# A change to a kernel

A Trainium2 kernel in Tile. Each change is traced through the code before it is run; then its result is given, and at the end why.

## The inputs

From the reference program:

~~~python
D_MODEL = 1024
BATCH = 1
SEQ = 512
DEPTH = 2
CHUNK = 64
Q_BLOCK = 128
N_MIXERS = 2
SB_HEADS = 16
SB_HEAD_DIM = D_MODEL // SB_HEADS
DIFF_HEADS = 8
DIFF_HEAD_DIM = D_MODEL // (2 * DIFF_HEADS)
DIFF_V_DIM = 2 * DIFF_HEAD_DIM
ROPE_THETA = 500000.0
ROT_DIM = DIFF_HEAD_DIM // 4
D_FF = -(-8 * D_MODEL // (3 * 256)) * 256
EPS = 1e-6
NEG_INF = -1e30
N_SB = (DEPTH + 1) // 2
N_DIFF = DEPTH // 2
kernel_name = 'hybrid_stickbreak_diffattn_swiglu'
_drawn_inputs = setup_inputs
def setup_inputs(seed: int = 0) -> dict:
    key = jax.random.key(seed)
    ks = jax.random.split(key, 16)
    f32 = jnp.float32
    d_attn = 3 * D_MODEL
    def normal(k, shape, scale):
        return jax.random.normal(k, shape, dtype=f32) * scale
    def gain(k, shape):
        return 1.0 + 0.02 * jax.random.normal(k, shape, dtype=f32)
    x = jax.random.normal(ks[0], (BATCH, SEQ, D_MODEL), dtype=f32)
    start = jax.random.randint(ks[1], (BATCH, 1), 0, 4096, dtype=jnp.int32)
    positions = start + jnp.arange(SEQ, dtype=jnp.int32)[None, :]
    return {
        'x': x,
        'positions': positions,
        'attn_norm': gain(ks[2], (DEPTH, D_MODEL)),
        'w_in': normal(ks[3], (DEPTH, D_MODEL, d_attn), D_MODEL ** -0.5),
        'w_out': normal(ks[4], (DEPTH, D_MODEL, D_MODEL), D_MODEL ** -0.5),
        'q_norm': gain(ks[5], (N_DIFF, DIFF_HEAD_DIM)),
        'k_norm': gain(ks[6], (N_DIFF, DIFF_HEAD_DIM)),
        'lambda_q1': normal(ks[7], (N_DIFF, DIFF_HEAD_DIM), 0.1),
        'lambda_k1': normal(ks[8], (N_DIFF, DIFF_HEAD_DIM), 0.1),
        'lambda_q2': normal(ks[9], (N_DIFF, DIFF_HEAD_DIM), 0.1),
        'lambda_k2': normal(ks[10], (N_DIFF, DIFF_HEAD_DIM), 0.1),
        'sub_norm': gain(ks[11], (N_DIFF, DIFF_V_DIM)),
        'ffn_norm': gain(ks[12], (DEPTH, D_MODEL)),
        'w_gate': normal(ks[13], (DEPTH, D_MODEL, D_FF), D_MODEL ** -0.5),
        'w_up': normal(ks[14], (DEPTH, D_MODEL, D_FF), D_MODEL ** -0.5),
        'w_down': normal(ks[15], (DEPTH, D_FF, D_MODEL), D_FF ** -0.5),
    }
def setup_inputs(seed=0):
    import zlib
    import numpy as np
    out = dict(_drawn_inputs(seed))
    spreads = {}
    factors = {'q_norm': 5.429,
     'k_norm': 5.455,
     'lambda_k1': 24.984,
     'lambda_q2': 28.878,
     'lambda_k2': 42.193,
     'sub_norm': 24.566,
     'ffn_norm': 2.99,
     'lambda_q1': 8.0}
    for name, (base, spread) in spreads.items():
        noise = np.random.default_rng([zlib.crc32(name.encode()), seed]).standard_normal(out[name].shape)
        drawn = base * np.exp(spread * noise) if base else spread * noise
        out[name] = __import__('jax').numpy.asarray(drawn.astype(out[name].dtype))
    for name, factor in factors.items():
        out[name] = (out[name] * factor).astype(out[name].dtype)
    return out
~~~

## The kernel

This version passes the check below.

~~~python
import math
from contextlib import ExitStack
import concourse.bass as bass
import concourse.tile as tile
from concourse import mybir
from concourse.masks import make_identity
from concourse._compat import with_exitstack
F32 = mybir.dt.float32
F32R = mybir.dt.float32r
BF16 = mybir.dt.bfloat16
I32 = mybir.dt.int32
AF = mybir.ActivationFunctionType
ALU = mybir.AluOpType
AX = mybir.AxisListType
PSUM = bass.MemoryType.PSUM
P = 128
S = 512
D = 1024
DFF = 2816
KT = D // P
TT = S // P
EPS = 1e-6
NEG = -1e30
LAM_INIT = 0.8 - 0.6 * math.exp(-0.3)
ROPE_THETA = 500000.0
ROT = 16
RSQRT_MAGIC = float(0x5F3759DF)
TCK = dict(schedule_with_timeline_sim=True)
HP = 28
THIRDS = ((0, 8), (8, 8), (16, 6))
TWO_PI_A = 6.28125
TWO_PI_B = 2029.0 / 2.0**20
TWO_PI_C = 2.0 * math.pi - TWO_PI_A - TWO_PI_B
@with_exitstack
def trunk(
    ctx: ExitStack,
    tc: tile.TileContext,
    xT: bass.AP,
    pos: bass.AP,
    g_attn: bass.AP,
    g_ffn: bass.AP,
    wqk0: bass.AP,
    wv0: bass.AP,
    wqk1: bass.AP,
    wv1: bass.AP,
    wo: bass.AP,
    wgu: bass.AP,
    wd0: bass.AP,
    wd1: bass.AP,
    wd2: bass.AP,
    q_norm: bass.AP,
    k_norm: bass.AP,
    lq1: bass.AP,
    lk1: bass.AP,
    lq2: bass.AP,
    lk2: bass.AP,
    sub_norm: bass.AP,
    outT: bass.AP,
):
    nc = tc.nc
    V, A, G, T = nc.vector, nc.scalar, nc.gpsimd, nc.tensor
    const = ctx.enter_context(tc.tile_pool(name="const", bufs=1))
    xp = ctx.enter_context(tc.tile_pool(name="xp", bufs=1))
    hp = ctx.enter_context(tc.tile_pool(name="hp", bufs=HP))
    wp = ctx.enter_context(tc.tile_pool(name="wp", bufs=3))
    tmp = ctx.enter_context(tc.tile_pool(name="tmp", bufs=4))
    sm = ctx.enter_context(tc.tile_pool(name="sm", bufs=4))
    mm = ctx.enter_context(tc.tile_pool(name="mm", bufs=2, space=PSUM))
    x = [xp.tile([P, S], F32, name=f"x{i}") for i in range(KT)]
    ga = const.tile([P, 2 * KT], F32, name="ga")
    gf = const.tile([P, 2 * KT], F32, name="gf")
    nc.scalar.dma_start(out=ga, in_=g_attn)
    nc.sync.dma_start(out=x[0], in_=xT[0])
    ident = const.tile([P, P], F32, name="ident")
    make_identity(nc, ident)
    identb = const.tile([P, P], BF16, name="identb")
    V.tensor_copy(identb, ident)
    ones = const.tile([P, P], F32, name="ones")
    V.memset(ones, 1.0)
    mask_sb = const.tile([P, P], BF16, name="mask_sb")
    V.memset(mask_sb, 0.0)
    G.affine_select(
        out=mask_sb,
        in_=mask_sb,
        pattern=[[-1, P]],
        compare_op=ALU.is_gt,
        fill=NEG,
        base=0,
        channel_multiplier=1,
    )
    mask_ch = const.tile([P, P], BF16, name="mask_ch")
    V.memset(mask_ch, 0.0)
    V.memset(mask_ch[0:64, 64:128], NEG)
    def wload(ap, cols=1024, eng=V):
        raw = wp.tile([P, 1024], F32, tag="raw", name="wraw")
        hi = wp.tile([P, 1024], F32R, tag="hi", name="whi")
        lo = wp.tile([P, 1024], F32R, tag="lo", name="wlo")
        nc.sync.dma_start(out=raw[:, :cols], in_=ap)
        A.activation(hi[:, :cols], raw[:, :cols], AF.Copy)
        eng.tensor_tensor(
            lo[:, :cols], raw[:, :cols], hi.bitcast(F32)[:, :cols], op=ALU.subtract
        )
        return hi, lo
    turn = [0]
    def wload_mix(ap):
        turn[0] += 1
        return wload(ap, eng=G if turn[0] % 3 == 0 else V)
    def rsqrt(v, n):
        u = sm.tile([P, 16], F32, tag="rs_u", name="rs_u")[:, :n]
        t = sm.tile([P, 16], F32, tag="rs_t", name="rs_t")[:, :n]
        V.tensor_scalar(
            u.bitcast(I32), v.bitcast(I32), -0.5, RSQRT_MAGIC, op0=ALU.mult, op1=ALU.add
        )
        for _ in range(3):
            V.scalar_tensor_tensor(t, u, -0.5, u, op0=ALU.mult, op1=ALU.mult)
            V.tensor_tensor(t, t, v, op=ALU.mult)
            V.scalar_tensor_tensor(u, t, 1.5, u, op0=ALU.add, op1=ALU.mult)
        return u
    class Norm:
        def __init__(self, g, off, want_bc):
            self.g, self.off = g, off
            self.want_bc, self.done = want_bc, False
            self.h = []
            self.s = tmp.tile([P, S], F32, tag="ssum", bufs=1, name="ssum")
        def scaled(self, i):
            gc = self.g[:, self.off + i : self.off + i + 1]
            hi = hp.tile([P, S], F32R, tag="t", name="hhi")
            lo = hp.tile([P, S], F32R, tag="t", name="hlo")
            A.activation(hi, x[i], AF.Copy, scale=gc)
            V.scalar_tensor_tensor(
                lo, x[i], gc, hi.bitcast(F32), op0=ALU.mult, op1=ALU.subtract
            )
            self.h.append((hi, lo))
        def square(self, i, eng=None):
            sq = self.s if i == 0 else tmp.tile([P, S], F32, tag="tmp", name="sq")
            if eng is None:
                A.activation(sq, x[i], AF.Square)
            else:
                eng.tensor_tensor(sq, x[i], x[i], op=ALU.mult)
            if i > 0:
                V.tensor_tensor(self.s, self.s, sq, op=ALU.add)
        def tile_done(self, i):
            self.scaled(i)
            self.square(i)
        def finish(self):
            if self.done:
                return
            self.done = True
            bc = self.want_bc
            ps = mm.tile([P, S], F32, tag="mm", name="ps_ss")
            for t in range(TT):
                T.matmul(
                    ps[:, t : t + 1],
                    self.s[:, t * P : (t + 1) * P],
                    ones[:, 0:1],
                    start=True,
                    stop=True,
                )
            v = sm.tile([P, 16], F32, tag="rs_v", name="rs_v")[:, :TT]
            V.tensor_scalar(v, ps[:, :TT], 1.0 / D, EPS, op0=ALU.mult, op1=ALU.add)
            u = rsqrt(v, TT)
            self.rstd = const.tile([P, TT], F32, tag=f"rstd_{self.off}_{self.g is gf}", name="rstd")
            V.tensor_copy(self.rstd, u)
            if bc:
                dg = tmp.tile([P, S], F32, tag="tmp", name="dg")
                V.tensor_tensor(
                    dg.rearrange("p (t q) -> p t q", t=TT),
                    ident.unsqueeze(1).to_broadcast([P, TT, P]),
                    self.rstd.unsqueeze(2).to_broadcast([P, TT, P]),
                    op=ALU.mult,
                )
                pb = mm.tile([P, S], F32, tag="mm", name="ps_bc")
                T.matmul(pb, ones, dg, start=True, stop=True)
                self.bc = tmp.tile([P, S], F32, tag="rbc", bufs=1, name="rbc")
                A.activation(self.bc, pb, AF.Copy)
    def mm3(ps, lh, rh, first, last):
        T.matmul(ps, lh[0], rh[0], start=first, stop=False)
        T.matmul(ps, lh[0], rh[1], start=False, stop=False)
        T.matmul(ps, lh[1], rh[0], start=False, stop=last)
    def gemm_t(ps, w, h, n=KT):
        for k in range(n):
            c = slice(k * P, (k + 1) * P)
            mm3(ps, (w[0][:, c], w[1][:, c]), h[k], k == 0, k == n - 1)
    def gemm_nat(unit_aps, h, evac, pre=None):
        ws = [wload_mix(ap) for ap in unit_aps]
        for t in range(TT):
            ts_ = slice(t * P, (t + 1) * P)
            ps = mm.tile([P, S], F32, tag="mm", name="ps_nat")[:, :256]
            for k in range(KT):
                w = ws[k // 4]
                c = slice((k % 4) * 256, (k % 4 + 1) * 256)
                mm3(
                    ps,
                    (h[k][0][:, ts_], h[k][1][:, ts_]),
                    (w[0][:, c], w[1][:, c]),
                    k == 0,
                    k == KT - 1,
                )
            if pre is not None and t == 0:
                pre()
            evac(t, ps)
    def out_proj(layer, half, og, hook=None, alt=None):
        for g in range(4):
            w = wload_mix(wo[layer, half, g])
            for mi in range(2):
                m = g * 2 + mi
                if alt is not None and m % 2 == 1:
                    ps = alt.tile([P, S], F32, tag="sc", name="ps_o")
                else:
                    ps = mm.tile([P, S], F32, tag="mm", name="ps_o")
                for kk in range(4):
                    c = slice(kk * 256 + mi * P, kk * 256 + (mi + 1) * P)
                    mm3(ps, (w[0][:, c], w[1][:, c]), og[kk], kk == 0, kk == 3)
                V.tensor_tensor(x[m], x[m], ps, op=ALU.add)
                if hook is not None:
                    hook(m)
    def stack_q(pool, src):
        q2 = pool.tile([P, 2, S], F32R, tag="q2", name="q2")
        for e in range(2):
            r = slice(e * 64, e * 64 + 64)
            o = slice(64 - e * 64, 128 - e * 64)
            A.activation(q2[r, e], src[r], AF.Copy)
            V.tensor_tensor(q2[o, e], src[r], q2.bitcast(F32)[r, e], op=ALU.subtract)
        return q2
    def stack_k(pool, src):
        k2 = pool.tile([P, 2, 2, S], F32R, tag="k2", name="k2")
        for e in range(2):
            r = slice(e * 64, e * 64 + 64)
            o = slice(64 - e * 64, 128 - e * 64)
            A.activation(k2[r, 0, e], src[r], AF.Copy)
            V.tensor_tensor(
                k2[r, 1, e], src[r], k2.bitcast(F32)[r, 0, e], op=ALU.subtract
            )
            G.dma_start(out=k2[o, :, e], in_=k2[r, :, e])
        return k2
    def scores(ps, q2, k2, e, qt, mask):
        n = max(2, qt + 1) * P
        qs = slice(qt * P, (qt + 1) * P)
        T.matmul(ps[:, :n], q2[:, e, qs], k2[:, 0, e, :n], start=True, stop=False)
        T.matmul(ps[:, qs], identb, mask, start=False, stop=False)
        T.matmul(ps[:, :n], q2[:, e, qs], k2[:, 1, e, :n], start=False, stop=True)
    def wt_group(tpp, wts, g, w0, w1):
        tiles = [(0, None)] if g == 0 else [(1, (0, 1)), (2, None)]
        for idx, kts in tiles:
            hi, lo = wts[idx]
            tp = tpp.tile([P, S], F32, tag="tp", name="tp")
            if kts is None:
                kt = 2 * g
                c0, c1 = slice(kt * P, (kt + 1) * P), slice((kt + 1) * P, (kt + 2) * P)
                T.transpose(tp[:, 128:256], w1[:, c1], ident)
                T.transpose(tp[:, 256:384], w0[:, c0], ident)
                T.transpose(tp[:, 384:512], w1[:, c0], ident)
                r = slice(128, 512)
            else:
                for kt in kts:
                    c = slice(kt * P, (kt + 1) * P)
                    T.transpose(tp[:, kt * 256 : kt * 256 + 128], w0[:, c], ident)
                    T.transpose(tp[:, kt * 256 + 128 : kt * 256 + 256], w1[:, c], ident)
                r = slice(0, 512)
            A.activation(hi[:, r], tp[:, r], AF.Copy)
            V.tensor_tensor(lo[:, r], tp[:, r], hi.bitcast(F32)[:, r], op=ALU.subtract)
    def wt_chunks(wts, g):
        out = []
        for kt in range(2 * g + 2):
            if kt // 2 == g:
                hi, lo = wts[0 if g == 0 else 2]
                c = slice(256, 512) if kt % 2 == 0 else slice(0, 256)
            else:
                hi, lo = wts[1]
                c = slice(kt * 256, kt * 256 + 256)
            out.append((kt, hi[:, c], lo[:, c]))
        return out
    def make_wts(pool):
        wts = []
        for i in range(3):
            hi = pool.tile([P, S], F32R, name=f"wt_hi{i}", bufs=1)
            lo = pool.tile([P, S], F32R, name=f"wt_lo{i}", bufs=1)
            if i != 1:
                V.memset(hi.bitcast(F32)[:, 0:128], 0.0)
                V.memset(lo.bitcast(F32)[:, 0:128], 0.0)
            wts.append((hi, lo))
        return wts
    def stick_layer(norm, nxt, first):
        h = norm.h
        with ExitStack() as st:
            vp = st.enter_context(tc.tile_pool(name="vp0", bufs=2))
            sp = st.enter_context(tc.tile_pool(name="sp0", bufs=2))
            at = st.enter_context(tc.tile_pool(name="at0", bufs=2))
            wtp = st.enter_context(tc.tile_pool(name="wt0", bufs=1))
            scp = st.enter_context(tc.tile_pool(name="sc0", bufs=3, space=PSUM))
            tpp = st.enter_context(tc.tile_pool(name="tp0", bufs=2, space=PSUM))
            avp = st.enter_context(tc.tile_pool(name="av0", bufs=1, space=PSUM))
            wts = make_wts(wtp)
            def v_chunk(c):
                v = vp.tile([P, TT, 4, P], F32R, tag="v", name="v0")
                def evac(t, ps):
                    rs = norm.rstd[:, t : t + 1]
                    src = ps.rearrange("p (h d) -> p h d", d=64)
                    A.activation(v[:, t, :, 0:64], src, AF.Copy, scale=rs)
                    V.scalar_tensor_tensor(
                        v[:, t, :, 64:128],
                        src,
                        rs,
                        v.bitcast(F32)[:, t, :, 0:64],
                        op0=ALU.mult,
                        op1=ALU.subtract,
                    )
                gemm_nat([wv0[c, j] for j in range(2)], h, evac, norm.finish)
                return v
            def q_stack(p):
                ps = mm.tile([P, S], F32, tag="mm", name="ps_q")
                gemm_t(ps, first.pop() if first else wload_mix(wqk0[p]), h)
                return stack_q(sp, ps)
            def k_stack(p):
                ps = mm.tile([P, S], F32, tag="mm", name="ps_k")
                gemm_t(ps, wload_mix(wqk0[8 + p]), h)
                t32 = tmp.tile([P, S], F32, tag="tmp", name="k32")
                V.tensor_tensor(t32, ps, norm.bc, op=ALU.mult)
                return stack_k(sp, t32)
            q2 = q_stack(0)
            norm.finish()
            k2 = k_stack(0)
            rp = sm.tile([P, TT], F32, tag="rp", bufs=1, name="rp")
            rn = sm.tile([P, TT], F32, tag="rn", bufs=1, name="rn")
            V.tensor_scalar_mul(rp, norm.rstd, 0.125)
            V.tensor_scalar_mul(rn, norm.rstd, -0.125)
            def weights(q2, k2, e, qt):
                n = (qt + 1) * P
                ps = scp.tile([P, S], F32, tag="sc", name="sc")
                scores(ps, q2, k2, e, qt, mask_sb)
                keep = at.tile([P, S], F32, tag="keep", name="keep")
                w = at.tile([P, S], F32, tag="w", bufs=4, name="w")
                c = slice(qt, qt + 1)
                A.activation(keep[:, :n], ps[:, :n], AF.Sigmoid, scale=rn[:, c])
                A.activation(w[:, :n], ps[:, :n], AF.Sigmoid, scale=rp[:, c])
                qq = at.tile([P, S], F32, tag="qq", name="qq")
                V.tensor_tensor_scan(
                    qq[:, :n][:, ::-1],
                    keep[:, :n][:, ::-1],
                    ones[:, 0:1].to_broadcast([P, n]),
                    1.0,
                    ALU.mult,
                    ALU.mult,
                )
                eng = G if qt % 2 == 1 else V
                eng.tensor_tensor(w[:, : n - 1], w[:, : n - 1], qq[:, 1:n], op=ALU.mult)
                return w
            def attend(hd, g, q2, k2, v, av):
                e = hd % 2
                w0 = weights(q2, k2, e, 2 * g)
                w1 = weights(q2, k2, e, 2 * g + 1)
                wt_group(tpp, wts, g, w0, w1)
                ch = wt_chunks(wts, g)
                o = av[:, g * 256 : g * 256 + 256]
                for i, (kt, hi, lo) in enumerate(ch):
                    l = v[:, kt, hd % 4]
                    T.matmul(o, l, hi, start=i == 0, stop=False)
                    T.matmul(o, l, lo, start=False, stop=i == len(ch) - 1)
            def av_done(e, av, o32):
                r = slice(e * 64, e * 64 + 64)
                t = tmp.tile([P, S], F32, tag="tmp", name="avt")
                A.activation(t[0:64], av[64:128], AF.Copy)
                V.tensor_tensor(o32[r], av[0:64], t[0:64], op=ALU.add)
            v = v_chunk(0)
            og = []
            for p in range(8):
                o32 = at.tile([P, S], F32, tag="o32", name="o32")
                av = avp.tile([P, S], F32, tag="av", name="av")
                attend(2 * p, 0, q2, k2, v, av)
                if p < 7:
                    q2n = q_stack(p + 1)
                attend(2 * p, 1, q2, k2, v, av)
                av_done(0, av, o32)
                if p < 7:
                    k2n = k_stack(p + 1)
                av = avp.tile([P, S], F32, tag="av", name="av")
                attend(2 * p + 1, 0, q2, k2, v, av)
                if p % 2 == 1 and p < 7:
                    vn = v_chunk(p // 2 + 1)
                else:
                    vn = v
                attend(2 * p + 1, 1, q2, k2, v, av)
                av_done(1, av, o32)
                hi = hp.tile([P, S], F32R, tag="t", name="ohi")
                lo = hp.tile([P, S], F32R, tag="t", name="olo")
                A.activation(hi, o32, AF.Copy)
                V.tensor_tensor(lo, o32, hi.bitcast(F32), op=ALU.subtract)
                og.append((hi, lo))
                q2, k2, v = q2n, k2n, vn
                if p == 6:
                    out_proj(0, 0, og[0:4])
            out_proj(0, 1, og[4:8], nxt.tile_done, scp)
    def ffn(layer, norm, hook):
        h = norm.h
        with ExitStack() as st:
            ap_ = st.enter_context(tc.tile_pool(name=f"ffa{layer}", bufs=24))
            ft = st.enter_context(tc.tile_pool(name=f"fft{layer}", bufs=3))
            fm = st.enter_context(tc.tile_pool(name=f"ffm{layer}", bufs=6, space=PSUM))
            for j, (f0, nf) in enumerate(THIRDS):
                a = []
                for f in range(f0, f0 + nf):
                    wg = wload(wgu[layer, 0, f])
                    pg = fm.tile([P, S], F32, tag="fm", name="ps_g")
                    gemm_t(pg, wg, h)
                    wu = wload(wgu[layer, 1, f])
                    pu = fm.tile([P, S], F32, tag="fm", name="ps_u")
                    gemm_t(pu, wu, h)
                    norm.finish()
                    g32 = ft.tile([P, S], F32, tag="g32", name="g32")
                    V.tensor_tensor(g32, pg, norm.bc, op=ALU.mult)
                    A.activation(g32, g32, AF.Silu)
                    u32 = ft.tile([P, S], F32, tag="u32", name="u32")
                    V.tensor_tensor(u32, pu, norm.bc, op=ALU.mult)
                    V.tensor_tensor(u32, u32, g32, op=ALU.mult)
                    hi = ap_.tile([P, S], F32R, tag="a", name="ahi")
                    lo = ap_.tile([P, S], F32R, tag="a", name="alo")
                    A.activation(hi, u32, AF.Copy)
                    V.tensor_tensor(lo, u32, hi.bitcast(F32), op=ALU.subtract)
                    a.append((hi, lo))
                wd = (wd0, wd1, wd2)[j]
                for m in range(KT):
                    w = wload(wd[layer, m], nf * P)
                    ps = fm.tile([P, S], F32, tag="fm", name="ps_d")
                    gemm_t(ps, w, a, nf)
                    V.tensor_tensor(x[m], x[m], ps, op=ALU.add)
                    if j == 2:
                        hook(m)
    cos = const.tile([P, TT, 8], F32, name="cos")
    sin = const.tile([P, TT, 8], F32, name="sin")
    gq = const.tile([P, 64], F32, name="gq")
    gk = const.tile([P, 64], F32, name="gk")
    gs = const.tile([P, 1], F32, name="gs")
    nlam = const.tile([P, 1], F32, name="nlam")
    phi = const.tile([P, 1], F32, name="phi")
    eps_phi = const.tile([P, 1], F32, name="eps_phi")
    thr = const.tile([P, 1], F32, name="thr")
    def setup_diff():
        with tc.tile_pool(name="setup", bufs=1) as sp:
            pi = sp.tile([P, TT], I32, name="pi")
            nc.sync.dma_start(out=pi, in_=pos)
            nc.sync.dma_start(out=gq, in_=q_norm.partition_broadcast(P))
            nc.sync.dma_start(out=gk, in_=k_norm.partition_broadcast(P))
            nc.sync.dma_start(out=gs, in_=sub_norm)
            V.tensor_scalar_mul(gq, gq, 0.125)
            V.tensor_tensor(gq[:, ROT:], gq[:, ROT:], gk[:, ROT:], op=ALU.mult)
            V.tensor_scalar_mul(gs, gs, 1.0 - LAM_INIT)
            es = []
            for i, (a, b) in enumerate(((lq1, lk1), (lq2, lk2))):
                ta = sp.tile([P, 64], F32, name=f"la{i}")
                tb = sp.tile([P, 64], F32, name=f"lb{i}")
                nc.sync.dma_start(out=ta, in_=a.partition_broadcast(P))
                nc.sync.dma_start(out=tb, in_=b.partition_broadcast(P))
                V.tensor_tensor(ta, ta, tb, op=ALU.mult)
                s = sp.tile([P, 1], F32, name=f"ls{i}")
                V.reduce_sum(s, ta, axis=AX.X)
                A.activation(s, s, AF.Exp)
                es.append(s)
            V.tensor_tensor(nlam, es[1], es[0], op=ALU.subtract)
            V.tensor_scalar_add(nlam, nlam, -LAM_INIT)
            V.tensor_scalar_mul(phi, nlam, -1.0)
            V.tensor_tensor(phi, phi, nlam, op=ALU.max)
            V.tensor_scalar_add(phi, phi, 1.0)
            V.reciprocal(phi, phi)
            V.tensor_scalar(eps_phi, phi, phi, EPS, op0=ALU.mult, op1=ALU.mult)
            V.tensor_scalar(thr, phi, 2.0**64, 1.8e19, op0=ALU.mult, op1=ALU.min)
            V.tensor_tensor(thr, thr, thr, op=ALU.mult)
            pf = sp.tile([P, TT], F32, name="pf")
            V.tensor_copy(pf, pi)
            r = sp.tile([P, TT, 8], F32, name="r")
            for j in range(8):
                f = float(
                    __import__("numpy").float32(ROPE_THETA ** (-(2.0 * j) / ROT))
                )
                V.tensor_scalar_mul(r[:, :, j], pf, f)
            k = sp.tile([P, TT, 8], F32, name="k")
            kh = sp.tile([P, TT, 8], F32, name="kh")
            def rnd(out, src, mul, magic):
                V.tensor_scalar(out, src, mul, magic, op0=ALU.mult, op1=ALU.add)
                V.tensor_scalar_add(out, out, -magic)
            def sub(kk, c):
                V.scalar_tensor_tensor(r, kk, -c, r, op0=ALU.mult, op1=ALU.add)
            m1 = 1.5 * 2.0**23
            for _ in range(2):
                rnd(k, r, 1.0 / (2.0 * math.pi), m1)
                rnd(kh, k, 1.0, m1 * 2.0**11)
                V.tensor_tensor(k, k, kh, op=ALU.subtract)
                sub(kh, TWO_PI_A)
                sub(kh, TWO_PI_B)
                sub(k, TWO_PI_A)
                sub(k, TWO_PI_B)
                sub(kh, TWO_PI_C)
                sub(k, TWO_PI_C)
            pi32 = 3.1415925
            V.tensor_scalar(r, r, -pi32, pi32, op0=ALU.max, op1=ALU.min)
            A.activation(sin, r, AF.Sin)
            A.activation(r, r, AF.Abs)
            V.tensor_scalar(r, r, -1.0, 0.5 * math.pi, op0=ALU.mult, op1=ALU.add)
            A.activation(cos, r, AF.Sin)
    def diff_layer(norm, nxt):
        h = norm.h
        with ExitStack() as st:
            vp = st.enter_context(tc.tile_pool(name="vp1", bufs=2))
            sp = st.enter_context(tc.tile_pool(name="sp1", bufs=2))
            qp = st.enter_context(tc.tile_pool(name="qp1", bufs=3))
            at = st.enter_context(tc.tile_pool(name="at1", bufs=2))
            wtp = st.enter_context(tc.tile_pool(name="wt1", bufs=1))
            scp = st.enter_context(tc.tile_pool(name="sc1", bufs=3, space=PSUM))
            tpp = st.enter_context(tc.tile_pool(name="tp1", bufs=2, space=PSUM))
            avp = st.enter_context(tc.tile_pool(name="av1", bufs=1, space=PSUM))
            wts = make_wts(wtp)
            def v_chunk(c):
                vh = vp.tile([P, TT, 256], F32R, tag="vh", name="v1h")
                vl = vp.tile([P, TT, 256], F32R, tag="vl", name="v1l")
                def evac(t, ps):
                    rs = norm.rstd[:, t : t + 1]
                    A.activation(vh[:, t], ps, AF.Copy, scale=rs)
                    V.scalar_tensor_tensor(
                        vl[:, t],
                        ps,
                        rs,
                        vh.bitcast(F32)[:, t],
                        op0=ALU.mult,
                        op1=ALU.subtract,
                    )
                gemm_nat([wv1[c, j] for j in range(2)], h, evac, norm.finish)
                return vh, vl
            def qk_chunk(c, which):
                t_ = qp.tile([P, TT, 256], F32, tag="qk", name="qk_nat")
                ss = sm.tile([P, 16], F32, tag="rs_v", name="qk_ss")
                def evac(t, ps):
                    A.activation(t_[:, t], ps, AF.Copy, scale=norm.rstd[:, t : t + 1])
                    if t % 2 == 1:
                        sq = tmp.tile([P, S], F32, tag="tmp", name="qk_sq")
                        A.activation(
                            sq.rearrange("p (t d) -> p t d", t=2),
                            t_[:, t - 1 : t + 1],
                            AF.Square,
                        )
                        V.reduce_sum(
                            ss[:, (t - 1) * 4 : (t + 1) * 4],
                            sq.rearrange("p (g d) -> p g d", d=64),
                            axis=AX.X,
                        )
                gemm_nat([wqk1[which * 4 + c, j] for j in range(2)], h, evac, norm.finish)
                V.tensor_scalar(ss, ss, 1.0 / 64, EPS, op0=ALU.mult, op1=ALU.add)
                u = rsqrt(ss, 16)
                f3 = t_.rearrange("p t (g d) -> p (t g) d", d=64)
                V.tensor_tensor(
                    f3, f3, u.unsqueeze(2).to_broadcast([P, 16, 64]), op=ALU.mult
                )
                g_ = gq if which == 0 else gk[:, :ROT]
                fg = f3 if which == 0 else f3[:, :, :ROT]
                G.tensor_tensor(
                    fg, fg, g_.unsqueeze(1).to_broadcast(list(fg.shape)), op=ALU.mult
                )
                f4 = t_.rearrange("p t (g d) -> p t g d", d=64)
                x1, x2 = f4[:, :, :, 0:8], f4[:, :, :, 8:16]
                cb = cos.unsqueeze(2).to_broadcast([P, TT, 4, 8])
                sb = sin.unsqueeze(2).to_broadcast([P, TT, 4, 8])
                m = [
                    sm.tile([P, TT, 4, 8], F32, tag=f"rope{i}", bufs=1, name=f"rope{i}")
                    for i in range(4)
                ]
                G.tensor_tensor(m[0], x1, cb, op=ALU.mult)
                G.tensor_tensor(m[1], x2, sb, op=ALU.mult)
                G.tensor_tensor(m[2], x2, cb, op=ALU.mult)
                G.tensor_tensor(m[3], x1, sb, op=ALU.mult)
                G.tensor_tensor(x1, m[0], m[1], op=ALU.subtract)
                G.tensor_tensor(x2, m[2], m[3], op=ALU.add)
                return t_
            def head_stacks(qn, kn, hh):
                out = []
                for src, stack in ((qn, stack_q), (kn, stack_k)):
                    tp = tpp.tile([P, S], F32, tag="tp", name="tqk")
                    for t in range(TT):
                        T.transpose(
                            tp[:, t * P : (t + 1) * P],
                            src[:, t, hh * P : (hh + 1) * P],
                            ident,
                        )
                    out.append(stack(sp, tp))
                return out
            def weights(q2, k2, qt):
                n = (qt + 1) * P
                nm = sm.tile([P, 2], F32, tag="nm", name="nm")
                ss = sm.tile([P, 2], F32, tag="s12", name="s12")
                e1 = at.tile([P, S], F32, tag="e1", bufs=4, name="e1")
                e2 = at.tile([P, S], F32, tag="e2", name="e2")
                for e, o in ((0, e1), (1, e2)):
                    ps = scp.tile([P, S], F32, tag="sc", name="sc")
                    scores(ps, q2, k2, e, qt, mask_ch)
                    V.reduce_max(nm[:, e : e + 1], ps[:, :n], axis=AX.X, negate=True)
                    A.activation(
                        o[:, :n],
                        ps[:, :n],
                        AF.Exp,
                        bias=nm[:, e : e + 1],
                        accum_out=ss[:, e : e + 1],
                    )
                c = sm.tile([P, 2], F32, tag="c", name="c")
                V.reciprocal(c, ss)
                G.tensor_tensor(
                    e1[:, :n], e1[:, :n], c[:, 0:1].to_broadcast([P, n]), op=ALU.mult
                )
                V.tensor_tensor(c[:, 1:2], c[:, 1:2], nlam, op=ALU.mult)
                V.scalar_tensor_tensor(
                    e1[:, :n], e2[:, :n], c[:, 1:2], e1[:, :n], op0=ALU.mult, op1=ALU.add
                )
                return e1
            def attend(hh, g, q2, k2, v, av):
                w0 = weights(q2, k2, 2 * g)
                w1 = weights(q2, k2, 2 * g + 1)
                wt_group(tpp, wts, g, w0, w1)
                ch = wt_chunks(wts, g)
                o = av[:, g * 256 : g * 256 + 256]
                hs = slice(hh * P, (hh + 1) * P)
                for i, (kt, hi, lo) in enumerate(ch):
                    mm3(
                        o,
                        (v[0][:, kt, hs], v[1][:, kt, hs]),
                        (hi, lo),
                        i == 0,
                        i == len(ch) - 1,
                    )
            def head_out(av):
                ot = tmp.tile([P, S], F32, tag="tmp", name="ot")
                A.activation(ot, av, AF.Copy, scale=phi)
                tp = tpp.tile([P, S], F32, tag="tp", name="tn")
                for t in range(TT):
                    c = slice(t * P, (t + 1) * P)
                    T.transpose(tp[:, c], ot[:, c], ident)
                sq = tmp.tile([P, S], F32, tag="tmp", name="osq")
                A.activation(sq, tp, AF.Square)
                v = sm.tile([P, 16], F32, tag="rs_v", name="o_ss")[:, :TT]
                V.reduce_sum(v, sq.rearrange("p (t d) -> p t d", d=P), axis=AX.X)
                fin = sm.tile([P, TT], F32, tag="fin", name="fin")
                V.tensor_scalar(fin, v, thr, None, op0=ALU.is_lt)
                V.tensor_scalar(v, v, 1.0 / P, eps_phi, op0=ALU.mult, op1=ALU.add)
                u = rsqrt(v, TT)
                V.tensor_tensor(u, u, fin, op=ALU.mult)
                on = tmp.tile([P, S], F32, tag="tmp", name="on")
                V.tensor_tensor(
                    on.rearrange("p (t d) -> p t d", d=P),
                    tp.rearrange("p (t d) -> p t d", d=P),
                    u.unsqueeze(2).to_broadcast([P, TT, P]),
                    op=ALU.mult,
                )
                tb = tpp.tile([P, S], F32, tag="tp", name="tb")
                for t in range(TT):
                    c = slice(t * P, (t + 1) * P)
                    T.transpose(tb[:, c], on[:, c], ident)
                hi = hp.tile([P, S], F32R, tag="t", name="ohi")
                lo = hp.tile([P, S], F32R, tag="t", name="olo")
                A.activation(hi, tb, AF.Copy, scale=gs)
                V.scalar_tensor_tensor(
                    lo, tb, gs, hi.bitcast(F32), op0=ALU.mult, op1=ALU.subtract
                )
                return hi, lo
            qn, kn = qk_chunk(0, 0), qk_chunk(0, 1)
            st_next = head_stacks(qn, kn, 0)
            v = vn = v_chunk(0)
            og = []
            for hd in range(8):
                hh = hd % 2
                q2, k2 = st_next
                if hh == 0:
                    st_next = head_stacks(qn, kn, 1)
                av = avp.tile([P, S], F32, tag="av", name="av")
                attend(hh, 0, q2, k2, v, av)
                if hh == 0 and hd < 6:
                    qn = qk_chunk(hd // 2 + 1, 0)
                    kn = qk_chunk(hd // 2 + 1, 1)
                if hh == 1 and hd < 7:
                    st_next = head_stacks(qn, kn, 0)
                attend(hh, 1, q2, k2, v, av)
                if hh == 1 and hd < 7:
                    vn = v_chunk(hd // 2 + 1)
                if hd == 7:
                    out_proj(1, 0, og[0:4])
                og.append(head_out(av))
                v = vn
            out_proj(1, 1, og[4:8], nxt.tile_done, scp)
    def store(m):
        nc.sync.dma_start(out=outT[m], in_=x[m])
    n0 = Norm(ga, 0, True)
    first = [wload(wqk0[0])]
    for i in range(1, KT):
        nc.sync.dma_start(out=x[i], in_=xT[i])
    nc.sync.dma_start(out=gf, in_=g_ffn)
    for i in range(KT):
        n0.scaled(i)
    for i in range(KT):
        n0.square(i, G)
    n1 = Norm(gf, 0, True)
    stick_layer(n0, n1, first)
    setup_diff()
    n2 = Norm(ga, KT, False)
    ffn(0, n1, n2.tile_done)
    n3 = Norm(gf, KT, True)
    diff_layer(n2, n3)
    ffn(1, n3, store)
_OUT = ("outT", (KT, P, S))
def _layout(i):
    import numpy as np
    c = np.ascontiguousarray
    w_in, w_out, w_down = i["w_in"], i["w_out"], i["w_down"]
    gu = np.stack([i["w_gate"], i["w_up"]], axis=1)
    d = w_down.reshape(2, 22, P, KT, P).transpose(0, 3, 2, 1, 4)
    return {
        "xT": c(i["x"].reshape(S, D).T).reshape(KT, P, S),
        "pos": c(i["positions"].reshape(TT, P).T),
        "g_attn": c(i["attn_norm"].reshape(2 * KT, P).T),
        "g_ffn": c(i["ffn_norm"].reshape(2 * KT, P).T),
        "wqk0": c(
            w_in[0, :, : 2 * D].reshape(KT, P, 16, P).transpose(2, 1, 0, 3)
        ).reshape(16, P, 1024),
        "wv0": c(
            w_in[0, :, 2 * D :].reshape(2, 4, P, 4, 256).transpose(3, 0, 2, 1, 4)
        ).reshape(4, 2, P, 1024),
        "wqk1": c(
            w_in[1, :, : 2 * D].reshape(2, 4, P, 8, 256).transpose(3, 0, 2, 1, 4)
        ).reshape(8, 2, P, 1024),
        "wv1": c(
            w_in[1, :, 2 * D :].reshape(2, 4, P, 4, 256).transpose(3, 0, 2, 1, 4)
        ).reshape(4, 2, P, 1024),
        "wo": c(
            w_out.reshape(2, 2, 4, P, 4, 256).transpose(0, 1, 4, 3, 2, 5)
        ).reshape(2, 2, 4, P, 1024),
        "wgu": c(gu.reshape(2, 2, KT, P, 22, P).transpose(0, 1, 4, 3, 2, 5)).reshape(
            2, 2, 22, P, 1024
        ),
        "wd0": c(d[:, :, :, 0:8]).reshape(2, KT, P, 1024),
        "wd1": c(d[:, :, :, 8:16]).reshape(2, KT, P, 1024),
        "wd2": c(d[:, :, :, 16:22]).reshape(2, KT, P, 768),
        "q_norm": i["q_norm"].reshape(64),
        "k_norm": i["k_norm"].reshape(64),
        "lq1": i["lambda_q1"].reshape(64),
        "lk1": i["lambda_k1"].reshape(64),
        "lq2": i["lambda_q2"].reshape(64),
        "lk2": i["lambda_k2"].reshape(64),
        "sub_norm": i["sub_norm"].reshape(P, 1),
    }
def kernel(**inputs):
    import numpy as np
    import concourse.bacc as bacc
    from concourse.bass_utils import run_bass_kernel_spmd
    laid = _layout({k: np.asarray(v) for k, v in inputs.items()})
    nc = bacc.Bacc("TRN2", target_bir_lowering=False, num_devices=1)
    arrays, args = {}, []
    for name, a in laid.items():
        a = np.ascontiguousarray(a)
        arrays[f"in_{name}"] = a
        args.append(
            nc.dram_tensor(
                f"in_{name}", a.shape, mybir.dt.from_np(a.dtype), kind="ExternalInput"
            ).ap()
        )
    name, shape = _OUT
    args.append(nc.dram_tensor(name, shape, F32, kind="ExternalOutput").ap())
    with tile.TileContext(nc) as tc:
        trunk(tc, *args)
    r = run_bass_kernel_spmd(nc, [arrays], core_ids=[0])
    o = np.asarray(r.results[0][name])
    return np.ascontiguousarray(o.reshape(D, S).T).reshape(1, S, D)
~~~

## The check

Each version is built for the chip and then run in the instruction-level simulator with its race detector on. The run must end, and the outputs must be finite and agree with the reference within bounds. A version can fail by a data race, a semaphore race, a deadlock, NaN or inf, wrong values, a read of memory that it has not written, or a refusal by the build. The simulator fills memory that was never written with NaN and refuses most reads of bytes that still belong to an earlier tile. Tile gives a tile its slot at its first write; tiles of one tag take their slots in the order in which the code first writes them, while other ready work may be reordered; a deadlock over slots is found when the kernel is built.

## Change 1, to the kernel above

~~~diff
--- before.py
+++ after.py
@@ -400,7 +400,8 @@
                 a = []
                 for f in range(f0, f0 + nf):
                     wg = wload(wgu[layer, 0, f])
-                    pg = fm.tile([P, S], F32, tag="fm", name="ps_g")
+                    fp, ftag = (mm, "mm") if f == 0 else (fm, "fm")
+                    pg = fp.tile([P, S], F32, tag=ftag, name="ps_g")
                     gemm_t(pg, wg, h)
                     wu = wload(wgu[layer, 1, f])
                     pu = fm.tile([P, S], F32, tag="fm", name="ps_u")
@@ -501,7 +502,7 @@
         with ExitStack() as st:
             vp = st.enter_context(tc.tile_pool(name="vp1", bufs=2))
             sp = st.enter_context(tc.tile_pool(name="sp1", bufs=2))
-            qp = st.enter_context(tc.tile_pool(name="qp1", bufs=3))
+            qp = st.enter_context(tc.tile_pool(name="qp1", bufs=4))
             at = st.enter_context(tc.tile_pool(name="at1", bufs=2))
             wtp = st.enter_context(tc.tile_pool(name="wt1", bufs=1))
             scp = st.enter_context(tc.tile_pool(name="sc1", bufs=3, space=PSUM))
@@ -669,12 +670,12 @@
                 attend(hh, 0, q2, k2, v, av)
                 if hh == 0 and hd < 6:
                     qn = qk_chunk(hd // 2 + 1, 0)
-                    kn = qk_chunk(hd // 2 + 1, 1)
                 if hh == 1 and hd < 7:
                     st_next = head_stacks(qn, kn, 0)
+                    vn = v_chunk(hd // 2 + 1)
                 attend(hh, 1, q2, k2, v, av)
-                if hh == 1 and hd < 7:
-                    vn = v_chunk(hd // 2 + 1)
+                if hh == 0 and hd < 6:
+                    kn = qk_chunk(hd // 2 + 1, 1)
                 if hd == 7:
                     out_proj(1, 0, og[0:4])
                 og.append(head_out(av))
~~~

### Trace

1. The diff in order.
 - `ffn`: at `f == 0`, `pg` moves from pool `fm`, tag "fm" (6 banks) to pool `mm`, tag "mm" (2 banks). Shape `[P, S]` F32 is still one bank.
 - `qp1`: `bufs` goes from 3 to 4, tag "qk", `[P, TT, 256]` F32, 4096 bytes per partition each.
 - Head loop: `kn = qk_chunk(..., 1)` moves behind `attend(hh, 1, ...)`. `vn = v_chunk(...)` moves in front of it. Tags qk, vh, vl, mm, raw/hi/lo and rs_v are touched.

2. Where does `f == 0` occur? `THIRDS` starts at 0, 8 and 16, so it occurs once per layer, at j=0. Pool `mm` was opened at the top and spans `ffn`. PSUM holds 2 + 6 = 8 banks as before. The destination is 2 KiB in one bank, written by TensorE from `start=True` at k=0, and VectorE reads it with SBUF `norm.bc` as the other input. That operand mix is legal.

3. Does `norm.finish()` starve on "mm"? First-write order is `pg`, `ps_ss`, `ps_bc`. `pg` is freed only by `V.tensor_tensor(g32, pg, norm.bc)`, and `norm.bc` comes from `ps_bc`, so `pg` holds one slot throughout. `ps_ss` takes the other after the last `ps_o` is added. Its sole reader is `V.tensor_scalar(v, ps[:, :TT], ...)`, ahead of `rsqrt`, `rstd` and `dg`, and depends on nothing from `pg`. After that read its slot is free and `ps_bc` takes it. Strict rotation would give `ps_bc` the slot of `pg` and close a cycle, but slots are allocated from the free pool. `n1` and `n3` both want `bc`, so both calls follow this path and both close.

4. Do all "mm" predecessors free? In the final `out_proj(..., nxt.tile_done, scp)`, m=0,2,4,6 use `mm`, and each is read by the add into `x[m]`. None depends on the next norm.

5. Does the fourth `qk` slot fit? Diff-layer bytes per partition, small tiles padded to 32:
 - const: 1920 (gains, identities, ones, masks) + 128 rstd + 256 cos/sin + 512 gq/gk + 160 = 2976.
 - xp 16384; hp 28×2048 = 57344; wp 9×4096 = 36864; tmp 6×2048 = 12288.
 - sm: 768 rs + 64 rp/rn + 2048 rope + 512 nm/s12/c/fin = 3392.
 - Subtotal: 129248.
 - vp1 16384; sp1 8192+16384 = 24576; qp1 16384; at1 8192+4096 = 12288; wt1 12288. Subtotal 81920.
 - Total: 211168. The Trainium skill's SBUF page gives 224 KiB less 16 KiB of scratch, about 208 KiB. The margin is about 1,700 bytes: thin, but positive.

6. Head loop, qk names. Before the loop, `qn`, `kn` are chunk 0.
 - hd=0: `head_stacks(qn, kn, 1)` is traced first, then `qn` becomes chunk 1, attend g=1 runs, then `kn` becomes chunk 1.
 - hd=1: `head_stacks(qn, kn, 0)` reads chunk 1 from both.
 - hd=4: chunk 3 for both. hd=5: its head 0. hd=6: `head_stacks(qn, kn, 1)` on chunk 3, with no new chunk.
 Four slots hold two old and two new. No use falls between the two reassignments, so pairs are never mixed.

7. Does the early `v_chunk` overwrite live V? At hd=1, `vn` is chunk 1 while `attend(hh, 1, q2, k2, v, av)` still takes `v`, chunk 0. `v = vn` comes after. vh and vl have two slots each, filled by chunks 0 and 1. At hd=3, chunk 2 needs the slot of chunk 0, whose last readers are in hd=1. At hd=5, chunk 3 takes chunk 1's slot, last read in hd=3. No cycle.

8. hp tag "t", 28 slots: 16 hold `n2.h`, and six heads through hd=5 fill 12 more. The head_out of hd=6 needs `h` freed. The last reader of `h` is `v_chunk(3)` at hd=5, now earlier in that trip. `out_proj(1, 0)` at hd=7 reads og[0:4], complete by then.

9. Other tags: each `gemm_nat` holds two of three hi/lo slots and evacuates each `mm` bank per t. `av` stays open on its own bank during the moved gemms. `rstd` is finished in the first chunk. q2/k2 order is unchanged, with two slots covering current and next head.

10. Forecast: no fault was found. The riskiest new access is the `ps_bc` write beside a live `pg`, closed by the `V.tensor_scalar` read that frees `ps_ss`. Next comes the SBUF margin of about 1,700 bytes.

Verdict before the run: it passes the check (chance of passing: 86 in 100).

### Result

The version passed the check.

## Why change 1 passed

A near version deadlocked:

~~~text
DeadlockException: Deadlock detected!
Tile ps_ss_3118 (needed by I-3119, InstMatmult from kernel.py::152) is waiting for a slot of tag 'mm' of pool 'mm' (bufs=2); all of that tag's slots are held by ps_g_3062, ps_u_3093.
Tile ps_g_3377 (needed by I-3378, InstMatmult from kernel.py::177) is waiting for a slot of tag 'fm' of pool 'ffm0' (bufs=6); all of that tag's slots are held by ps_g_3161, ps_g_3233, ps_g_3305, ps_u_3192, ps_u_3264, ps_u_3336.
Tile whi_3475 (needed by I-3478, InstActivation from kernel.py::99) is waiting for a slot of tag 'hi' of pool 'wp' (bufs=3); all of that tag's slots are held by whi_3372, whi_3403, whi_3444.
[cut]
~~~

From that version to this one:

~~~diff
--- before.py
+++ after.py
@@ -405,5 +405,5 @@
                     gemm_t(pg, wg, h)
                     wu = wload(wgu[layer, 1, f])
-                    pu = fp.tile([P, S], F32, tag=ftag, name="ps_u")
+                    pu = fm.tile([P, S], F32, tag="fm", name="ps_u")
                     gemm_t(pu, wu, h)
                     norm.finish()
~~~

The riskiest place is the first trip of `ffn`, where `pg` now takes one of the two "mm" banks and keeps it until `V.tensor_tensor(g32, pg, norm.bc, op=ALU.mult)`. That instruction waits for `norm.bc`, which `norm.finish()` makes through two more "mm" tiles, `ps_ss` and `ps_bc`. They can share the one remaining bank in turn: the only reader of `ps_ss` is `V.tensor_scalar(v, ps[:, :TT], 1.0 / D, EPS, ...)`, which needs nothing from `pg` and comes before `pb` is first written.

What leaves that bank free is `pu = fm.tile([P, S], F32, tag="fm", name="ps_u")`. The near version wrote `pu = fp.tile([P, S], F32, tag=ftag, name="ps_u")`, so at `f == 0` both products sat in "mm". Its message says this: `ps_ss_3118` waits while the slots are held by `ps_g_3062, ps_u_3093`. Both holders are read only with `norm.bc`, which depends on `ps_ss`, so the cycle is closed. The waits for `ps_g_3377` and `whi_3475` are likely the backlog behind it.

The deciding rule comes from the code and the message: a tile that waits for `norm.bc` must not hold the last slot that making `norm.bc` needs.

On a chip. No chip run of this version is shown, and a pass in the simulator leaves that open.

The trace in hindsight. The forecast was right. Step 3 decided it: `pg` "holds one slot throughout", and `ps_ss` and `ps_bc` pass the other between them. The near version's message fits this count, since adding `ps_u` leaves zero slots. Step 2's 2 + 6 = 8 banks and step 4's even-`m` use of "mm" recount correctly. Step 5's 129248 + 81920 = 211168 bytes, about 1,700 under the limit of about 208 KiB, also recounts, and the build's acceptance settles that doubt. Step 3's statement that slots come "from the free pool" rather than by strict rotation agrees with the pass.

To carry over. When a PSUM tile moves into a pool that a helper also uses before that tile's reader can run, count the slots held across the helper call and check that the helper's own tiles can still take turns in what remains.
